# A change to a kernel

A Trainium2 kernel in Tile. Each change is traced through the code before it is run; then its result is given, and at the end why.

## The inputs

From the reference program:

~~~python
D_MODEL = 1024
BATCH = 1
SEQ = 1024
DEPTH = 1
MIX_WIDTH = D_MODEL
HEAD_DIM = 64
N_HEADS = (MIX_WIDTH // 2) // HEAD_DIM
N_KV_HEADS = 2
ATTN_WIDTH = N_HEADS * HEAD_DIM
KV_WIDTH = N_KV_HEADS * HEAD_DIM
CONV_CH = MIX_WIDTH - ATTN_WIDTH
CONV_GROUPS = CONV_CH // HEAD_DIM
CONV_W = 31
IN_WIDTH = ATTN_WIDTH + 2 * KV_WIDTH + 2 * CONV_CH
Q_BLOCK = 128
GRID_W = 64
ROPE_THETA = 10000.0
ROPE_AXIS_DIM = HEAD_DIM // 2
N_KEYS = 128
N_EXPERTS = N_KEYS * N_KEYS
PEER_HEADS = 8
PEER_DQ = 256
PEER_TOPK = 16
TOKEN_CHUNK = 128
EPS = 1e-6
kernel_name = "hybrid_conv_gqa_peer_encoder"
_drawn_inputs = setup_inputs
def setup_inputs(seed: int = 0) -> dict:
    key = jax.random.key(seed)
    ks = jax.random.split(key, 16)
    f32 = jnp.float32
    nrm = lambda k, shp, sc: jax.random.normal(k, shp, f32) * sc
    return {
        "x": nrm(ks[0], (BATCH, SEQ, D_MODEL), 1.0),
        "norm1_g": 1.0 + nrm(ks[1], (D_MODEL,), 0.02),
        "w_in": nrm(ks[2], (D_MODEL, IN_WIDTH), D_MODEL ** -0.5),
        "q_norm_g": 1.0 + nrm(ks[3], (HEAD_DIM,), 0.02),
        "k_norm_g": 1.0 + nrm(ks[4], (HEAD_DIM,), 0.02),
        "conv_dw": nrm(ks[5], (CONV_W, 1, CONV_CH), CONV_W ** -0.5),
        "conv_b": nrm(ks[6], (CONV_CH,), 0.01),
        "conv_ln_g": 1.0 + nrm(ks[7], (CONV_CH,), 0.02),
        "conv_ln_b": nrm(ks[8], (CONV_CH,), 0.01),
        "w_out": nrm(ks[9], (MIX_WIDTH, D_MODEL), MIX_WIDTH ** -0.5),
        "norm2_g": 1.0 + nrm(ks[10], (D_MODEL,), 0.02),
        "peer_wq": nrm(ks[11], (D_MODEL, PEER_HEADS * PEER_DQ), D_MODEL ** -0.5),
        "peer_keys": nrm(ks[12], (2, N_KEYS, PEER_DQ // 2), (PEER_DQ // 2) ** -0.5),
        "peer_u": nrm(ks[13], (N_EXPERTS, D_MODEL), D_MODEL ** -0.5),
        "peer_v": nrm(ks[14], (N_EXPERTS, D_MODEL), 0.3),
        "final_g": 1.0 + nrm(ks[15], (D_MODEL,), 0.02),
    }
def setup_inputs(seed=0):
    import zlib
    import numpy as np
    out = dict(_drawn_inputs(seed))
    spreads = {}
    factors = {'norm1_g': 3.265,
     'q_norm_g': 8.0,
     'k_norm_g': 8.0,
     'conv_b': 14.269,
     'conv_ln_g': 11.79,
     'conv_ln_b': 23.676,
     'norm2_g': 9.994,
     'final_g': 8.215}
    for name, (base, spread) in spreads.items():
        noise = np.random.default_rng([zlib.crc32(name.encode()), seed]).standard_normal(out[name].shape)
        drawn = base * np.exp(spread * noise) if base else spread * noise
        out[name] = __import__('jax').numpy.asarray(drawn.astype(out[name].dtype))
    for name, factor in factors.items():
        out[name] = (out[name] * factor).astype(out[name].dtype)
    return out
~~~

## The kernel

This version passes the check below. Parts that the changes do not touch are left out, as marked.

~~~python
from contextlib import ExitStack
import ml_dtypes
import numpy as np
import concourse.bass as bass
import concourse.tile as tile
from concourse import mybir
F32 = mybir.dt.float32
F32R = mybir.dt.float32r
BF = mybir.dt.bfloat16
I32 = mybir.dt.int32
U32 = mybir.dt.uint32
AF = mybir.ActivationFunctionType
ALU = mybir.AluOpType
AX = mybir.AxisListType
PSUM = bass.MemoryType.PSUM
RIGHT = "right"
DRAM = bass.MemoryType.DRAM
P = 128
D = 1024
T = 1024
NT = T // P
DC = D // P
NH = 8
HD = 64
CW = 31
PAD = (CW - 1) // 2
NCT = 4
# ... lines 28 to 39 left out
WIN = 2
NVI = 3
NO2 = 2
GPE = 1.4
GCOST = 3.0
KT = 2
GLAST = 1
# ... lines 47 to 54 stand in the diff
KB = 2.6
# ... lines 56 to 68 stand in the diff
    V, A, G, PE, SY = nc.vector, nc.scalar, nc.gpsimd, nc.tensor, nc.sync
    def f(ap):
        return ap.bitcast(F32)
    def bc(ap, n, axis):
        s = list(ap.shape)
        return ap.unsqueeze(axis).to_broadcast(s[:axis] + [n] + s[axis:])
    def row(name):
# ... lines 76 to 80 left out
    const = ctx.enter_context(tc.tile_pool(name="const", bufs=1))
    small = ctx.enter_context(tc.tile_pool(name="small", bufs=4))
    dram = ctx.enter_context(tc.tile_pool(name="dram", bufs=1, space=DRAM))
# ... lines 84 to 89 left out
    def rpow(dst, src, n, scale):
        m = small.tile([P, 16], F32, name="rp")
        G.tensor_scalar(m[:, :n], src, scale, EPS, op0=ALU.mult, op1=ALU.add)
        G.tensor_tensor(dst, m[:, :n], mhalf[:, :n], op=ALU.pow)
    def rms_scale(src, junk):
        ss = small.tile([P, 1], F32, name="ss")
        A.activation(junk, src, AF.Square, accum_out=ss[:])
# ... lines 97 to 99 left out
    def split(hi, lo, src, hi_eng=A, lo_eng=V):
        if hi_eng is A:
            A.copy(hi, src)
        else:
            hi_eng.tensor_copy(hi, src)
        lo_eng.tensor_tensor(lo, src, f(hi), op=ALU.subtract)
    def mm3(ps, ah, al, bh, bl, start, stop):
        PE.matmul(ps, ah, bh, start=start, stop=False)
        PE.matmul(ps, ah, bl, start=False, stop=False)
        PE.matmul(ps, al, bh, start=False, stop=stop)
    with ExitStack() as fr:
        qk = fr.enter_context(tc.tile_pool(name="qk", bufs=1))
        Q = qk.tile([P, NT, NH * HD], F32, name="Q")
        KP = qk.tile([P, 2, T], F32R, name="KP")
        VV = qk.tile([P, NT, 2, 2, HD], F32R, name="VV")
        fold = qk.tile([P, HD], F32, name="fold")
        SY.dma_start(fold[:], I["fold"])
        cw = qk.tile([P, NCT, CW], F32, name="cw")
        cvec = qk.tile([P, 3, NCT], F32, name="cvec")
# ... lines 119 to 146 stand in the diff
            def add(self, gen, key, front=False):
                it = (gen, key)
                self.q.insert(0, it) if front else self.q.append(it)
            def adv(self, n):
                while n > 0 and self.q:
                    if next(self.q[0][0], "end") == "end":
                        left.discard(self.q.pop(0)[1])
# ... lines 154 to 160 stand in the diff
            st.enter_context(tc.manual_schedule())
            g1 = a_.tile([P, D], F32, name="g1", tag="w", bufs=12)
            gq = a_.tile([P, 4, HD], F32, name="gq")
            HT = [[a_.tile([P, 4, 512], F32R, name=f"HT{p}_{i}") for i in range(4)] for p in range(2)]
            raws = {}
            def hT(p, dc, t0, n):
                th, o = divmod(t0, 512)
                return HT[p][th * 2 + dc // 4][:, dc % 4, o:o + n]
# ... lines 169 to 180 left out
            order += [("ag", b) for c in (0, 1) for b in (NCT + c, c)]
            order += [("kv", j) for j in range(2)] + [("q", j) for j in range(4)]
            order += [("ag", b) for b in (NCT + 2, 2)]
            ol = dict(i=0)
            def more(n=1):
                for _ in range(n):
# ... lines 187 to 189 left out
            def prep_a(t):
                h = raws[("x", t)]
                rs = rms_scale(h[:], y[1][:])
                V.scalar_tensor_tensor(h[:], h[:], rs[:], g1[:], op0=ALU.mult, op1=ALU.mult)
            def prep_b(t):
                h = raws.pop(("x", t))
                th, o = divmod(t * P, 512)
                for q4 in range(2):
                    pt = ps.tile([P, 4, P], F32, name="ptA", tag="t", bufs=4)
                    for j in range(4):
                        dc = q4 * 4 + j
                        PE.transpose(pt[:, j, :], h[:, dc * P:(dc + 1) * P], ident[:])
                    split(HT[0][th * 2 + q4][:, :, o:o + P], HT[1][th * 2 + q4][:, :, o:o + P], pt[:])
                more()
            WAG, WQ, PA = {}, {}, {}
            def wsplit_ag(b, lo_eng=V):
                raw = raws.pop(("ag", b))
                hl = [a_.tile([P, DC, P], F32R, name="wag", tag="w", bufs=12) for _ in range(2)]
                split(hl[0][:], hl[1][:], raw[:].rearrange("p (c n) -> p c n", c=DC), lo_eng=lo_eng)
                WAG[b] = hl
                more()
            def wsplit_q(kind, j, lo_eng):
                raw = raws.pop((kind, j))
                hl = [a_.tile([P, D], F32R, name=f"w{kind}{p}{j}", tag="w", bufs=12) for p in range(2)]
                split(hl[0][:], hl[1][:], raw[:], lo_eng=lo_eng)
# ... lines 215 to 237 stand in the diff
                per = D // n
                for dc in range(DC):
                    for s3 in range(3):
                        w = WQ[kind, dc // per][(0, 1, 0)[s3]]
                        PE.matmul(p[:, :n], hT((0, 0, 1)[s3], dc, t * P, P), w[:, dc % per * n:(dc % per + 1) * n],
                                  start=dc == 0 and s3 == 0, stop=dc == DC - 1 and s3 == 2)
# ... lines 244 to 249 left out
            def rope_ld(t):
                r = a_.tile([P, 4, HD], F32, name="rope", tag="rope", bufs=3)
                SY.dma_start(r[:, 0:2, :], I["rope"][t])
                RP[t] = r
            def rope_w(t, g0):
                r = RP[t]
                for cs in range(2):
                    V.tensor_tensor(r[:, 2 + cs, :], r[:, cs, :], gq[:, g0 + cs, :], op=ALU.mult)
            def norm1(t, src, nh, tag):
                sq = a_.tile([P, nh * HD], F32, name="sq", tag=tag, bufs=RH if tag == "h" else 3)
                A.activation(sq[:], src, AF.Square)
                ss = small.tile([P, 10], F32, name="ss10")
                V.tensor_reduce(ss[:, :nh], sq[:].rearrange("p (h d) -> p h d", d=HD), axis=AX.X, op=ALU.add)
                rs10 = small.tile([P, 10], F32, name="rs10")
                rpow(rs10[:, :nh], ss[:, :nh], nh, 1.0 / HD)
                NQ[t, nh] = rs10
            def norm2(t, src, nh, tag, dst):
                rs10 = NQ.pop((t, nh))
                rope = RP[t]
                n = a_.tile([P, nh, HD], F32, name="h", tag=tag, bufs=RH if tag == "h" else 3)
                V.tensor_tensor(n[:], src.rearrange("p (h d) -> p h d", d=HD), bc(rs10[:, :nh], HD, 2), op=ALU.mult)
                t2 = a_.tile([P, nh, HD], F32, name="t2", tag=tag, bufs=RH if tag == "h" else 3)
                for half in range(2):
# ... lines 273 to 275 left out
                    V.tensor_tensor(o, i0, bc(i1, nh, 1), op=ALU.mult)
                G.tensor_tensor(n[:], n[:], bc(rope[:, 2, :], nh, 1), op=ALU.mult)
                G.tensor_tensor(dst, n[:], t2[:], op=ALU.add)
            def k1(t):
                norm1(t, PK[t][:, 0:128], 2, "nk")
                v = PK[t][:, 128:256].rearrange("p (k d) -> p k d", k=2)
                split(VV[:, t, :, 0, :], VV[:, t, :, 1, :], v)
            def k2(t):
                kr = a_.tile([P, 2, HD], F32, name="kr", tag="kr", bufs=2)
                norm2(t, PK.pop(t)[:, 0:128], 2, "nk", kr[:])
                KR[t] = kr
            def k3(t):
                kr = KR.pop(t)
                kd = a_.tile([P, 2, 2, HD], F32, name="kd", tag="kd", bufs=1)
                V.tensor_copy(kd[:], bc(kr[:], 2, 2))
                pk = ps.tile([P, 4, P], F32, name="pk", tag="t", bufs=4)
# ... lines 292 to 294 left out
                A.copy(dst, pk[:, 0:2, :])
                V.tensor_tensor(dst[HD:], pk[HD:, 0:2, :], f(dst[HD:]), op=ALU.subtract)
            def q1(t):
                norm1(t, PQ[t][:], 8, "h")
            def q2(t):
                norm2(t, PQ.pop(t)[:], 8, "h", Q[:, t, :].rearrange("p (h d) -> p h d", d=HD))
# ... lines 301 to 309 left out
            wsplit_ag(7, G)
            prep_a(3)
            prep_b(2)
            wsplit_ag(3, G)
            prep_b(3)
            prep_a(4)
            SY.dma_start(cw[:], I["conv_w"])
            SY.dma_start(cvec[:], I["conv_vec"])
            for j, nm in enumerate(["q_norm_g", "k_norm_g"]):
                a = I[nm]
                SY.dma_start(gq[:, 2 * j, :], row(nm))
                for b4 in range(4):
# ... lines 322 to 347 stand in the diff
                        ag_mm(c, th, k)
                        if c == 0 and th == 1:
                            wsplit_ag(1 + 4 * k)
                        if c == 1 and th == 0:
# ... lines 352 to 370 stand in the diff
            def kb(t):
                k2(t)
                RP.pop(t)
            def qa(t):
                rope_w(t, 0)
                q1(t)
# ... lines 377 to 390 left out
            for t in range(NT):
                q_mm(t)
                if t == 0:
                    ka(NT - 1)
                    kb(NT - 2)
                    k3(NT - 3)
                    kb(NT - 1)
# ... lines 398 to 403 stand in the diff
                if t > 1:
                    q2(t - 2)
                if t + 1 < NT:
                    rope_ld(t + 1)
                if t == 2:
                    wsplit_ag(6, V)
                if t == 4:
                    wsplit_ag(2, V)
            for th in range(2):
                for k in (1, 0):
                    ag_mm(2, th, k)
                    if th == 0 and k == 1:
                        qa(NT - 1)
                        q2(NT - 2)
# ... lines 418 to 431 stand in the diff
        g2p = ExitStack()
        g2 = g2p.enter_context(tc.tile_pool(name="g2p", bufs=1, side=RIGHT)).tile([P, D], F32, name="g2")
        with ExitStack() as st:
# ... lines 435 to 442 stand in the diff
            V.tensor_scalar(chalf[:], cvec[:, 1:3, :], 0.5, None, op0=ALU.mult)
            def layernorm_steps(th):
                vv = small.tile([P, 4], F32, name="vv")
                rv = small.tile([P, 4], F32, name="rv")
                s_ = slice(th * 512, th * 512 + 512)
                yield "p"
                pm = side_bank("pm")
                for c in range(NCT):
                    PE.matmul(pm[:], avg[:], y[c][:, s_], start=c == 0, stop=c == NCT - 1)
                for c in range(NCT):
# ... lines 453 to 456 left out
                for t2 in (0, 2):
                    yield "q"
                    qs = {}
                    for t4 in (t2, t2 + 1):
                        qs[t4] = b_.tile([P, 4, P], F32, name="csq", tag="csq", bufs=2)
                        for c in range(NCT):
                            A.activation(qs[t4][:, c, :], y[c][:, th * 512 + t4 * P:th * 512 + t4 * P + P], AF.Square)
                    yield "p"
                    if t2 == 0:
                        pv = side_bank("pv")
                    for t4 in (t2, t2 + 1):
                        for c in range(NCT):
                            PE.matmul(pv[:, 2 * t4:2 * t4 + 2], qs[t4][:, c, :], ones[:, 0:2], start=c == 0, stop=c == NCT - 1)
# ... lines 470 to 473 left out
                dg = b_.tile([P, 4, P], F32, name="dg", tag="csq", bufs=2)
                for t4 in range(4):
                    V.tensor_scalar(dg[:, t4, :], ident[:], rv[:, t4:t4 + 1], None, op0=ALU.mult)
                yield "p"
                pr = side_bank("pr")
                for t4 in range(4):
                    PE.matmul(pr[:, t4 * P:(t4 + 1) * P], ones[:], dg[:, t4, :], start=True, stop=True)
                for c in range(NCT):
                    if c % 2 == 0:
                        yield "q"
                    V.tensor_tensor(y[c][:, s_], y[c][:, s_], pr[:], op=ALU.mult)
                    G.tensor_scalar(y[c][:, s_], y[c][:, s_], chalf[:, 0, c:c + 1], chalf[:, 1, c:c + 1], op0=ALU.mult, op1=ALU.add)
                aux.append(silu_steps(th))
                if th:
                    aux.append(wo_raws())
            def silu_steps(th):
                s_ = slice(th * 512, th * 512 + 512)
                for c in range(NCT + 1):
                    if c < NCT:
                        m = cm_.tile([P, 512], F32, name="th", tag="cm", bufs=2)
                        A.activation(m[:], y[c][:, s_], AF.Tanh)
                    if c > 0:
                        V.scalar_tensor_tensor(y[c - 1][:, s_], mp[:], 1.0, y[c - 1][:, s_], op0=ALU.add, op1=ALU.mult)
                    mp = m
                    yield
            aux = []
            def aux_adv():
                while aux:
                    if next(aux[0], "end") != "end":
                        return
                    aux.pop(0)
            WO = {}
            def wo_split(c):
                WO[c] = [b_.tile([P, D], F32R, name=f"wo{c}{p}", tag="wo", bufs=8)[:] for p in range(2)]
                split(*WO[c], X[:, 4 + c, :], lo_eng=G)
                x_load(4 + c)
            def x_load(t):
                SY.dma_start(X[:, t, :], I["x"][t * P:(t + 1) * P, :])
            def mms(po, mT, c0, n0, cs):
                for c in cs:
                    mm3(po, mT[0][:, c, :], mT[1][:, c, :], WO[c0 + c][0][:, n0:n0 + 512], WO[c0 + c][1][:, n0:n0 + 512],
                        c == 0, c == 3)
            def mixed():
# ... lines 517 to 531 stand in the diff
                    yield "c"
                    V.tensor_tensor(X[:, t, n0:n0 + 512], X[:, t, n0:n0 + 512], po[:], op=ALU.add)
            def outproj_conv():
                mts, pos = {}, {}
                def mk(t):
                    mts[t] = mixed()
                    for c in range(NCT):
                        split(mts[t][0][:, c, :], mts[t][1][:, c, :], y[c][:, t * P:(t + 1) * P])
                def xadd(t):
                    V.tensor_tensor(X[:, t, :], X[:, t, :], pos.pop(t)[:], op=ALU.add)
                seq = [*range(NG, NT), *range(NG)]
                mk(seq[0])
                for j, t in enumerate(seq):
                    if j + 1 < NT:
                        mk(seq[j + 1])
                    pos[t] = ps.tile([P, D], F32, name="pwo", tag="S", bufs=2)
# ... lines 548 to 550 left out
                    if j:
                        xadd(seq[j - 1])
                        if j < 3:
                            junk = b_.tile([P, T], F32, name="Pm", tag="Pm", bufs=2)
                            RS2[seq[j - 1]] = rms_scale(X[:, seq[j - 1], :], junk[:])
                xadd(seq[-1])
            def wo_raws():
                for c in range(4, 8):
                    yield
                    r = cv.tile([P, D], F32, name="wor", tag="hp", bufs=4)
                    SY.dma_start(r[:], I["w_out"][c])
                    WO[c] = r
            def wo_conv():
                for c in range(4, 8):
                    hl = [PT[p][:, c - 4].rearrange("p a b -> p (a b)") for p in range(2)]
                    split(hl[0], hl[1], WO[c][:], lo_eng=V if c % 2 else G)
                    WO[c] = hl
            units = [(t, h) for t in range(NT) for h in range(NH)]
            NU = len(units)
            QD, qT, Pm_, mo_, sums_, S_ = {}, {}, {}, {}, {}, {}
            pend = []
            convq = []
            side = dict(it=None, ln=0)
# ... lines 574 to 580 stand in the diff
                hit = it[1] == s
                if hit:
                    it[1] = next(it[0], None)
                side["it"] = it if it[1] is not None else None
                return hit
            def qd_copy(g):
                t, h = units[4 * g]
                qd = b_.tile([P, 4, 2, HD], F32, name="qd", tag="qd", bufs=1)
                A.copy(qd[:], bc(Q[:, t, h * HD:(h + 4) * HD].rearrange("p (h d) -> p h d", d=HD), 2, 2))
                QD[g] = qd
            def qt_make(g):
                qd = QD.pop(g)
                pt = ps.tile([P, 4, P], F32, name="ptq", tag="pt", bufs=2)
                for j in range(4):
                    PE.transpose(pt[:, j, :], qd[:, j].rearrange("p a b -> p (a b)"), ident[:])
                qh = b_.tile([P, 4, P], F32R, name="qh", tag="qh", bufs=2)
                ql = b_.tile([P, 4, P], F32R, name="ql", tag="ql", bufs=2)
                split(qh[:], ql[:], pt[:])
                qT[g] = (qh, ql)
            def s_mm(u):
                t, h = units[u]
                kv = h // (NH // 2)
                qh, ql = qT[u // 4]
                S = ps.tile([P, T], F32, name="S", tag="S", bufs=2)
# ... lines 605 to 613 left out
            def s_exp(u):
                t, h = units[u]
                S = S_.pop(u)
                if h == 0:
                    sums_[t] = small.tile([P, NH], F32, name="sums")
                mx = MX.pop(u)
                Pm = b_.tile([P, T], F32, name="Pm", tag="Pm", bufs=2)
                A.activation(Pm[:], S[:], AF.Exp, bias=mx[:], accum_out=sums_[t][:, h:h + 1])
                Pm_[u] = Pm
            PT = [b_.tile([P, 4, NT, P], F32R, name=f"PT{p}") for p in range(2)]
            def p_tr(u, q4):
                Pm = Pm_[u] if q4 == 0 else Pm_.pop(u)
                pt = ps.tile([P, 4, P], F32, name="ptP", tag="pt", bufs=2)
                for j in range(4):
                    PE.transpose(pt[:, j, :], Pm[:, (q4 * 4 + j) * P:(q4 * 4 + j + 1) * P], ident[:])
                split(PT[0][:, u % 4, q4 * 4:q4 * 4 + 4, :], PT[1][:, u % 4, q4 * 4:q4 * 4 + 4, :], pt[:])
            OT = {}
            def pv(u):
                t, h = units[u]
                kv = h // (NH // 2)
                op = ps.tile([P, 2 * P + P], F32, name="ot", tag="op", bufs=1)
                ot = op[:, :2 * P].rearrange("p (a q) -> p a q", a=2)
                for kt in range(NT):
                    for p in range(2):
                        PE.matmul(ot, VV[:, kt, kv].rearrange("p a d -> p (a d)"), PT[p][:, u % 4:u % 4 + 2, kt, :],
                                  start=kt == 0 and p == 0, stop=kt == NT - 1 and p == 1)
                os_ = b_.tile([P, 2, P], F32, name="os", tag="os", bufs=1)
                A.copy(os_[:], ot)
                OT[u] = (op, os_)
            def pfold(u):
                t, h = units[u]
                op, os_ = OT.pop(u)
                if h == 0:
                    mo_[t] = b_.tile([P, NH, HD], F32, name="mo", tag="mo", bufs=2)
                fo = op[:, 2 * P:].rearrange("p (h d) -> p h d", d=HD)
                for j in range(2):
                    PE.matmul(fo[:, j, :], os_[:, j, :], fold[:], start=True, stop=True)
                rz = small.tile([P, 2], F32, name="rz")
                V.reciprocal(rz[:], sums_[t][:, h:h + 2])
                V.tensor_tensor(mo_[t][:, h:h + 2, :], fo, bc(rz[:], HD, 2), op=ALU.mult)
                if h == NH - 2:
                    mo = mo_.pop(t)
                    pend.append(outproj(t, mo[:].rearrange("p a b -> p (a b)")))
            for c in range(4):
                SY.dma_start(X[:, 4 + c, :], I["w_out"][c])
            SY.dma_start(g2[:], row("norm2_g"))
            for t in range(4):
                x_load(t)
            qd_copy(0)
            qt_make(0)
            s_mm(0)
            s_mm(1)
# ... lines 666 to 668 left out
            for u in range(NU + 4):
                g = (u + 4) // 4
                def parts(ch):
                    if ch == "0" and u < NU:
                        p_tr(u, 0)
                    elif ch == "1" and u < NU:
                        p_tr(u, 1)
                    elif ch == "e" and u + 1 < NU:
                        s_exp(u + 1)
                    elif ch == "d" and u % 4 == 0 and 4 * g < NU:
                        qd_copy(g)
                    elif ch == "s" and u + 2 < NU:
                        s_mm(u + 2)
                    elif ch == "m" and u + 2 < NU:
                        s_max(u + 2)
                    elif ch == "q" and u % 4 == 1 and 4 * g < NU and (u + 3) // 4 == g:
                        qt_make(g)
                    elif ch == "v" and u % 2 == 0 and 0 < u <= NU:
                        pv(u - 2)
                    elif ch == "f" and u % 2 == 1 and 1 < u <= NU + 1:
                        pfold(u - 3)
                    elif ch == "p":
# ... lines 691 to 710 stand in the diff
            ct_v.adv(1000)
            ct_p.adv(1000)
            while side["ln"] < 2:
                convq.append(layernorm_steps(side["ln"]))
                side["ln"] += 1
            while convq or aux or 7 not in WO:
# ... lines 717 to 720 left out
            while side["it"] is not None or pend:
# ... lines 722 to 732 left out
    gp = ctx.enter_context(tc.tile_pool(name="gp", bufs=1))
    h_ = ExitStack()
    hp_ = h_.enter_context(tc.tile_pool(name="hnp", bufs=1))
    HN = [hp_.tile([P, DC, TD], F32R, name=f"HN{p}") for p in range(2)]
    rp = h_.enter_context(tc.tile_pool(name="rp", bufs=1))
    QB = rp.tile([P, 3, 512], F32, name="QB")
    uu = h_.enter_context(tc.tile_pool(name="uu", bufs=1))
    ph_ = ExitStack()
    psh = ph_.enter_context(tc.tile_pool(name="psH", bufs=1, space=PSUM))
    u_ = ExitStack()
    tk = u_.enter_context(tc.tile_pool(name="tk", bufs=1))
    up = u_.enter_context(tc.tile_pool(name="up", bufs=1))
    psu = u_.enter_context(tc.tile_pool(name="psU", bufs=1, space=PSUM))
    u_.enter_context(tc.manual_schedule())
# ... lines 747 to 755 left out
    def hnorm_a(t, wp, g2):
        h = wp.tile([P, D], F32, name="hn", tag="hn", bufs=2)
        rs = RS2.pop(t) if t in RS2 else rms_scale(X[:, t, :], h[:])
        V.scalar_tensor_tensor(h[:], X[:, t, :], rs[:], g2[:], op0=ALU.mult, op1=ALU.mult)
        if t < NG:
            A.dma_start(HND[t], h[:])
        return h
    def hnorm_b(t, h):
        dst, o = (HG, t * P) if t < NG else (HN, (t - NG) * P)
        for q4 in range(2):
            pt = psu.tile([P, 4, P], F32, name="ptH", tag="g", bufs=2)
            for j in range(4):
                PE.transpose(pt[:, j, :], h[:, (q4 * 4 + j) * P:(q4 * 4 + j + 1) * P], ident[:])
            split(dst[0][:, q4 * 4:q4 * 4 + 4, o:o + P], dst[1][:, q4 * 4:q4 * 4 + 4, o:o + P], pt[:])
# ... lines 770 to 777 left out
    hb = dict(n=0)
# ... lines 779 to 781 left out
    def wsplit(b):
        if b < len(blocks):
            hi = uu.tile([P, DC, P], F32R, name="wqh", tag="uh", bufs=2)
            lo = uu.tile([P, DC, P], F32R, name="wql", tag="ul", bufs=2)
            split(hi[:], lo[:], wst.pop(("raw", b))[:], lo_eng=V if b < 2 * PH else G)
            wst["w", b] = (hi, lo)
    def wmat(b, s):
        p, blk = blocks[b]
        (src, o, t0, n) = passes[p][s]
# ... lines 791 to 793 left out
        for dc in range(DC):
            mm3(pq[:, :N], hi[:, dc, :], lo[:, dc, :], src[0][:, dc, o * P:o * P + N],
                src[1][:, dc, o * P:o * P + N], dc == 0, dc == DC - 1)
        if s == len(passes[p]) - 1:
            wst.pop(("w", b))
    def wevac(b, s):
# ... lines 800 to 802 left out
        A.copy(qt[:, :N], wst.pop(("pq", b, s))[:, :N])
# ... lines 804 to 812 left out
    def wstore(b, s):
        p, blk = blocks[b]
        (src, o, t0, n) = passes[p][s]
        so = QB[:, 2, :].rearrange("p (t n) -> p t n", n=NK)[:, :n, :]
        A.copy(so, wst.pop(("sp", b, s))[:, :n, :])
        A.dma_start(SD[t0:t0 + n, :, blk, :].rearrange("t p n -> p t n"), so)
        stored[p, s, blk] = clk["t"]
    stored = {}
    clk = dict(t=0.0)
# ... lines 822 to 840 left out
    def top16(items, n):
        rs = []
        for src, vals, idx in items:
            V.max(vals[:, 0:8], src)
        for src, vals, idx in items:
            V.max_index(idx[:, 0:8], vals[:, 0:8], src)
        for src, vals, idx in items:
            r = tk.tile([P, NK], F32, name="mr", tag="mr", bufs=2)
            V.match_replace(r[:, :n], vals[:, 0:8], src, NEG)
            rs.append(r)
        for (src, vals, idx), r in zip(items, rs):
            V.max(vals[:, 8:16], r[:, :n])
        for (src, vals, idx), r in zip(items, rs):
# ... lines 854 to 866 left out
    def topk2(t):
# ... lines 868 to 870 left out
        V.tensor_scalar(xf[:, 0], xf[:, 0], float(NK), None, op0=ALU.mult)
        cs = tk.tile([P, PH, NCAND], F32, name="cs", tag="cs", bufs=1)
        ci = tk.tile([P, PH, NCAND], F32, name="ci", tag="ci", bufs=1)
        for (dst, src) in ((cs, v), (ci, xf)):
            o = 0
            a = 0
            while a < KK:
# ... lines 878 to 881 left out
                G.tensor_tensor(dst[:, :, o:o + na * nb].rearrange("p h (a b) -> p h a b", a=na),
                                bc(src[:, 0, :, a:b], nb, 3), bc(src[:, 1, :, 0:nb], na, 2), op=ALU.add)
# ... lines 884 to 895 left out
        A.activation(d[:], d[:], AF.Exp)
        e = tk.tile([P, PH, KK], F32, name="e", tag="e", bufs=1)
        eqs = {}
        def diff(hd):
            if hd < PH:
                eqs[hd] = tk.tile([P, KK, NCAND], F32, name="eq", tag="eq", bufs=2)
                io = iota[:, :NCAND].unsqueeze(1).to_broadcast([P, KK, NCAND])
                G.tensor_tensor(eqs[hd][:], bc(pf[:, hd, :], NCAND, 2), io, op=ALU.subtract)
# ... lines 904 to 906 left out
        for hd in range(PH):
            eq = eqs.pop(hd)
            V.scalar_tensor_tensor(eq[:], eq[:], 0.0, bc(ci[:, hd, :], KK, 1), op0=ALU.is_equal, op1=ALU.mult)
            V.tensor_reduce(e[:, hd, :], eq[:], axis=AX.X, op=ALU.add)
# ... lines 911 to 913 left out
        V.tensor_reduce(z[:], d[:], axis=AX.X, op=ALU.add)
# ... lines 915 to 917 left out
        g = pool.tile([P, PH * KK], F32, name=f"g{t}" if t < NG else "g", **({} if t < NG else dict(tag="g", bufs=1)))
        V.tensor_tensor(g[:].rearrange("p (h k) -> p h k", h=PH), d[:], bc(rz[:], KK, 2), op=ALU.mult)
        ei = pool.tile([P, PH * KK], I32, name=f"ei{t}" if t < NG else "ei", **({} if t < NG else dict(tag="ei", bufs=1)))
# ... lines 921 to 924 left out
        else:
# ... lines 926 to 931 left out
            V.tensor_tensor(ii, fi[:], fi[:], op=ALU.mult)
# ... lines 933 to 941 left out
            for b in range(4):
                r = slice(b * 32, b * 32 + 32)
                for y, a in enumerate((fi, qi, ii)):
                    A.copy(L[y * 32:y * 32 + 32, b, 0:2, :], a[r, :, :])
                yield HOLD
                for y in range(3):
                    A.copy(L[y * 32:y * 32 + 32, b, 2, :], gs[r, y, :])
# ... lines 949 to 952 left out
    gs_ = dict(g=0, prep=0, ev=0, diff=0)
# ... lines 954 to 964 left out
    def gprep(g):
        d1, d2 = dsq.pop(g)
        o2 = gb.tile([P, 4, NK], F32, name="o2", tag="o2", bufs=NO2)
        A.activation(o2[:], d2[:], AF.Relu, bias=1.0)
        o1 = gb.tile([P, 4, NK], F32, name="o1", tag="o1", bufs=2)
        A.activation(o1[:], d1[:], AF.Relu)
# ... lines 971 to 977 left out
    def gevac(g):
        pg = gps.pop(g)
        b, q = divmod(g, TB // 4)
        if q == 0:
            gblk[b] = [gb.tile([P, NK // GQ, TB], F32, name="gblk", tag="gblk", bufs=NGB) for _ in range(GQ)]
        w = NK // GQ
        for k in range(GQ):
            A.copy(gblk[b][k][:, :, q * 4:q * 4 + 4].rearrange("p i t -> p t i"), pg[:, :, k * w:k * w + w])
        if q == TB // 4 - 1:
            for k in range(GQ):
                A.dma_start(GD[b, :, k * w:k * w + w, :], gblk[b][k][:])
            gblk.pop(b)
    class Gather:
        def __init__(self):
# ... lines 992 to 997 left out
            self.ps = None
# ... lines 999 to 1010 left out
        def to_psum(self, ps):
            self.ps = ps
            if self.nc < self.limit:
                ph, t, k = self.seq[self.nc]
                if k:
                    A.copy(ps, X[:, t, :] if ph else self.h(t))
        def issue(self):
            ph, t, k = self.seq[self.ni]
            if self.slots is None:
                rows = [rp.tile([P, NG, D], F32, name="rows", tag="HG", bufs=2) for _ in range(2)]
                self.slots = [r[:, j, :] for r in rows for j in range(NG)]
            r = self.slots.pop(0)
            G.indirect_dma_start(out=r, out_offset=None, in_=I["peer_v" if ph else "peer_u"],
# ... lines 1024 to 1033 left out
        def adv(self, n=1):
            for _ in range(n):
                if not self.ready():
                    return
                self.fill()
                ph, t, k = self.seq[self.nc]
                r = self.rows.pop(self.nc)
                self.nc += 1
                ps = self.ps
                if ph == 0:
                    h = self.h(t) if ps is None else ps
                    if k == 0:
                        self.hh[t] = gp.tile([P, P], F32, name=f"hh{t}")
                        if ps is not None:
                            self.stage(t)
                            A.copy(ps, self.staged[t])
                            self.slots.append(self.staged.pop(t))
                    jk = QB[:, 2, :].bitcast(BF)
                    V.scalar_tensor_tensor(jk, r, 1.0, h, op0=ALU.mult, op1=ALU.mult,
                                           accum_out=self.hh[t][:, k:k + 1])
                else:
                    if k == 0:
                        aa = gp.tile([P, P], F32, name=f"aa{t}")
                        A.activation(aa[:], self.hh[t][:], AF.Gelu_apprx_tanh)
                        V.tensor_tensor(aa[:], aa[:], gg[t][:], op=ALU.mult)
                        self.aa[t] = aa
                    xt = X[:, t, :]
                    if k == 0 and ps is not None:
                        A.copy(ps, xt)
                    to = xt if ps is None else ps
                    V.scalar_tensor_tensor(to, r, self.aa[t][:, k:k + 1], to, op0=ALU.mult, op1=ALU.add)
                    if k == P - 1 and ps is not None:
                        A.copy(xt, ps)
                self.slots.append(r)
                if ph and k == P - 4 and t + 1 < NG and ps is not None:
                    self.stage(t + 1)
# ... lines 1070 to 1082 left out
    def HE(i):
        return G if i in UI and UI[i] <= KM else A
    def usplit(i):
# ... lines 1086 to 1088 left out
        split(uh[:], ul[:], raw[:], hi_eng=HE(i), lo_eng=V if i in UI and UI[i] > KM else G)
        UW[i] = (uh, ul)
    def useg(i, hps, d0, d1):
        uh, ul = UW[i]
        for dc in range(d0, d1):
            for st3 in range(3):
                for j, (a, b) in enumerate(segs):
                    PE.matmul(hps[:, j, :b - a], (uh, uh, ul)[st3][:, dc, :], HN[(0, 1, 0)[st3]][:, dc, a:b],
                              start=dc == 0 and st3 == 0, stop=dc == DC - 1 and st3 == 2)
        if d1 == DC:
            UW.pop(i)
    def gelu_(hps, pool, bufs):
        ho = pool.tile([P, TD], F32, name="ho", tag="ho", bufs=bufs)
        A.activation(ho[:].rearrange("p (a b) -> p a b", a=len(segs)), hps[:, :len(segs), :SW], AF.Gelu_apprx_tanh)
        return ho
    korder = [3, 4, 5, 0, 6, 7, 1, 2]
    ks = dict(n1=0, n2=0, gen=None, ld=0, credit=0.0, last="")
# ... lines 1106 to 1136 left out
    def k_gat():
        if not ks.get("gat") or not gat.ready():
            return None
        gat.adv(1)
        return GCOST
    def kstep():
# ... lines 1143 to 1145 left out
        for nm, fn in order:
            c = fn()
# ... lines 1148 to 1188 left out
    ust = dict(i=0, seg=0, hps=None, prev=None)
    def ustep():
# ... lines 1191 to 1197 left out
        sg = ust["seg"]
        if sg == 0:
            ust["hps"] = hbank([P, 2, 512], "hps")
        useg(US[i], ust["hps"], 2 * sg, 2 * sg + 2)
        if sg == 1 and ust["prev"] is not None:
            ho = gelu_(ust["prev"], up, 1)
            SY.dma_start(HDm[i - 1], ho[:])
        if sg == 1 and i < KM:
# ... lines 1206 to 1214 left out
    with tc.tile_pool(name="wp", bufs=1) as wp:
# ... lines 1216 to 1224 left out
        for j, t in enumerate(order):
# ... lines 1226 to 1230 left out
            if j >= NA - 1:
                for _ in range(2):
# ... lines 1233 to 1235 left out
    gb = u_.enter_context(tc.tile_pool(name="gb", bufs=1))
# ... lines 1237 to 1260 left out
    with ExitStack() as vs:
        vp = vs.enter_context(tc.tile_pool(name="vp", bufs=1))
        gat.slots += [vp.tile([P, D], F32, name="rx", tag="rx", bufs=NROW)[:] for _ in range(NROW)]
        psv = vs.enter_context(tc.tile_pool(name="psV", bufs=1, space=PSUM))
        gf = None
        fq = []
        def final(t):
            o = gat.slots.pop(0)
            fq.append((t, o, rms_scale(X[:, t, :], o)))
            if len(fq) > FD:
                final2()
        def final2():
            t, o, rs = fq.pop(0)
            V.scalar_tensor_tensor(o, X[:, t, :], rs[:], gf, op0=ALU.mult, op1=ALU.mult)
            SY.dma_start(out[t * P:(t + 1) * P, :], o)
            gat.slots.append(o)
# ... lines 1277 to 1294 left out
        def vsplit(i):
# ... lines 1296 to 1298 left out
            split(vh[:], vl[:], raw[:], lo_eng=G)
            CH[i] = (vh, vl)
        hfree = [vp.tile([P, TD], F32, name=f"ho{j}")[:] for j in range(2)]
        hfree.append(QB[:, 0:2, :].rearrange("p a b -> p (a b)")[:, :TD])
# ... lines 1303 to 1306 left out
        def amake1(i):
            ho = HO[i]
            for hf in range(2):
                o = ho[:, hf * HT_:(hf + 1) * HT_].rearrange("p (b t) -> p b t", t=TB)
                V.tensor_tensor(o, o, gl[i - i % GCH, hf][:, :, i % GCH, :], op=ALU.mult)
            ah = vp.tile([P, TD], F32R, name="ah", tag="ah", bufs=WIN + 1)
            A.copy(ah[:], ho)
            AL[i] = ah
        def amake2(i):
# ... lines 1316 to 1319 left out
            hfree.append(ho)
        def uhalf(i, hf, ps, d0=0, d1=DC):
            a, b = segs[hf]
            uh, ul = UW[i]
            for dc in range(d0, d1):
                for st3 in range(3):
                    PE.matmul(ps[:, :b - a], (uh, uh, ul)[st3][:, dc, :], HN[(0, 1, 0)[st3]][:, dc, a:b],
                              start=dc == 0 and st3 == 0, stop=dc == DC - 1 and st3 == 2)
# ... lines 1328 to 1331 left out
        def ugelu(ho, hf, ps):
            a, b = segs[hf]
            A.activation(ho[:, a:b], ps[:, :b - a], AF.Gelu_apprx_tanh)
# ... lines 1335 to 1340 left out
        ug = dict(g=0, split=0, load=0, ps=None)
        def uahead():
            m = ug["g"] // 4
            if ug["split"] < min(m + 2, len(ulist)):
                usplit(ulist[ug["split"]])
                ug["split"] += 1
# ... lines 1347 to 1349 left out
        def ugroup():
# ... lines 1351 to 1354 left out
            if ug["split"] <= m:
                uahead()
            if d == 0:
                ug["ps"] = ubank()
            uhalf(i, hf, ug["ps"], d * DC // 2, (d + 1) * DC // 2)
            if d == 1:
                if hf == 0:
                    HO[i] = hfree.pop(0)
                ugelu(HO[i], hf, ug["ps"])
# ... lines 1364 to 1369 left out
        def rotate(w, i, wide):
# ... lines 1371 to 1376 left out
            for c in todo:
                ah, al, vh, vl = *AL[c], *CH[c]
                mm3(pr, ah[:, t * P:(t + 1) * P], al[:, t * P:(t + 1) * P], vh[:, n:n + 512],
                    vl[:, n:n + 512], c == todo[0], c == i)
            V.tensor_tensor(X[:, NG + t, n:n + 512], X[:, NG + t, n:n + 512], pr, op=ALU.add)
        ga = psv.tile([P, D], F32, name="ga")
        vs.enter_context(tc.manual_schedule())
# ... lines 1384 to 1406 left out
        def accum(i, js):
            ah, al, vh, vl = *AL[i], *CH[i]
            for j in js:
                t, n = pers[j]
                mm3(acc[j][:], ah[:, t * P:(t + 1) * P], al[:, t * P:(t + 1) * P], vh[:, n:n + 512],
# ... lines 1412 to 1511 left out
~~~

## The check

Each version is built for the chip and then run in the instruction-level simulator with its race detector on. The run must end, and the outputs must be finite and agree with the reference within bounds. A version can fail by a data race, a semaphore race, a deadlock, NaN or inf, wrong values, a read of memory that it has not written, or a refusal by the build. The simulator fills memory that was never written with NaN and refuses most reads of bytes that still belong to an earlier tile. Tile gives a tile its slot at its first write; tiles of one tag take their slots in the order in which the code first writes them, while other ready work may be reordered; a deadlock over slots is found when the kernel is built.

## Change 1, to the kernel above

~~~diff
--- before.py
+++ after.py
@@ -47,8 +47,8 @@
 FD = 2
 HOLD = -1.0
 ORD = "c01esmdqvpf"
-AV1 = 2
-AV0 = 1
+ORD2 = "c01pesmdcqvpf"
+AV0 = 2
 GQ = 4
 NGB = 5
 NS = 2
@@ -56,13 +56,13 @@
 NROW = 1
 RB = 2
 RH = 4
-CP1 = 3
-CP3 = 2
-AP1 = 1
+CP1 = 2
+CP2 = 1
+CP3 = 1
 AP0 = 2
-CV1 = 6
-CV2 = 3
-CV3 = 6
+CV1 = 7
+CV2 = 4
+CV3 = 5
 def peer_block(tc, I, out):
     nc = tc.nc
     ctx = ExitStack()
@@ -119,28 +119,28 @@
         y = [qk.tile([P, T], F32, name=f"y{c}") for c in range(NCT)]
         cv = fr.enter_context(tc.tile_pool(name="cv", bufs=4))
         cm_ = fr.enter_context(tc.tile_pool(name="cm", bufs=1))
+        psT = fr.enter_context(tc.tile_pool(name="psT", bufs=1, space=PSUM))
         hp = [None] * NCT
-        def taps_v(c, o):
-            yo = y[c][:, o:o + 512]
-            V.tensor_scalar(yo, hp[c][:, o:o + 512], cw[:, c, 0:1], cvec[:, 0, c:c + 1], op0=ALU.mult, op1=ALU.add)
+        def side_bank(name):
+            return psT.tile([P, 512], F32, name=name, tag="x", bufs=1)
+        def taps_v(c, o, n=512):
+            yo = y[c][:, o:o + n]
+            ac = side_bank("ac")[:, :n]
+            V.tensor_scalar(ac, hp[c][:, o:o + n], cw[:, c, 0:1], cvec[:, 0, c:c + 1], op0=ALU.mult, op1=ALU.add)
             yield
             for w in range(1, CW):
-                V.scalar_tensor_tensor(yo, hp[c][:, w + o:w + o + 512], cw[:, c, w:w + 1], yo, op0=ALU.mult, op1=ALU.add)
+                V.scalar_tensor_tensor(ac if w < CW - 1 else yo, hp[c][:, w + o:w + o + n], cw[:, c, w:w + 1], ac,
+                                       op0=ALU.mult, op1=ALU.add)
                 yield
-        def taps_p(c, o):
-            yo = y[c][:, o:o + 512]
-            G.tensor_scalar(yo, hp[c][:, o:o + 512], cw[:, c, 0:1], cvec[:, 0, c:c + 1], op0=ALU.mult, op1=ALU.add)
+        def taps_p(c, o, n=512):
+            yo = y[c][:, o:o + n]
+            G.tensor_scalar(yo, hp[c][:, o:o + n], cw[:, c, 0:1], cvec[:, 0, c:c + 1], op0=ALU.mult, op1=ALU.add)
             yield
             for w in range(1, CW):
                 m = cm_.tile([P, 512], F32, name="cm", tag="cm", bufs=2)
-                src = hp[c][:, w + o:w + o + 512]
-                if alone["on"]:
-                    G.tensor_scalar(m[:], src, cw[:, c, w:w + 1], 0.0, op0=ALU.mult, op1=ALU.add)
-                else:
-                    A.activation(m[:], src, AF.Copy, scale=cw[:, c, w:w + 1])
-                G.tensor_tensor(yo, yo, m[:], op=ALU.add)
+                G.tensor_scalar(m[:, :n], hp[c][:, w + o:w + o + n], cw[:, c, w:w + 1], 0.0, op0=ALU.mult, op1=ALU.add)
+                G.tensor_tensor(yo, yo, m[:, :n], op=ALU.add)
                 yield
-        alone = dict(on=False)
         class Steps:
             def __init__(self):
                 self.q = []
@@ -154,7 +154,10 @@
                     else:
                         n -= 1
         ct_v, ct_p = Steps(), Steps()
-        left = {(c, o) for c in range(NCT) for o in (0, 512)}
+        left = set()
+        def taps(q, fn, c, o, n=512, front=False):
+            left.add((c, o))
+            q.add(fn(c, o, n), (c, o), front)
         with ExitStack() as st:
             a_ = st.enter_context(tc.tile_pool(name="A", bufs=1))
             ps = st.enter_context(tc.tile_pool(name="psA", bufs=2, space=PSUM))
@@ -215,23 +218,22 @@
                 WQ[kind, j] = hl
                 more()
             def ag_mm(c, th, k):
-                if k == 1:
-                    PA[c, th] = ps.tile([P, 2, 512], F32, name="pa", tag="big", bufs=2)
+                PA[c, th, k] = ps.tile([P, 512], F32, name="pa", tag="big", bufs=3)
                 w = WAG[k * NCT + c]
                 for dc in range(DC):
-                    mm3(PA[c, th][:, k, :], w[0][:, dc, :], w[1][:, dc, :],
+                    mm3(PA[c, th, k][:], w[0][:, dc, :], w[1][:, dc, :],
                         hT(0, dc, th * 512, 512), hT(1, dc, th * 512, 512), dc == 0, dc == DC - 1)
             def ag_sg(c, th):
                 sg = y[2][:, th * 512:(th + 1) * 512]
-                A.activation(sg, PA[c, th][:, 1, :], AF.Sigmoid)
-                PA[c, th] = (PA[c, th], sg)
+                A.activation(sg, PA.pop((c, th, 1))[:], AF.Sigmoid)
+                PA[c, th] = sg
             def ag_mul(c, th):
-                pa, sg = PA.pop((c, th))
+                pa, sg = PA.pop((c, th, 0)), PA.pop((c, th))
                 if th == 0:
                     hp[c] = cv.tile([P, T + 2 * PAD], F32, name=f"hp{c}", tag="hp")
                     V.memset(hp[c][:, :PAD], 0.0)
                     V.memset(hp[c][:, PAD + T:], 0.0)
-                V.tensor_tensor(hp[c][:, PAD + th * 512:PAD + (th + 1) * 512], pa[:, 0, :], sg, op=ALU.mult)
+                V.tensor_tensor(hp[c][:, PAD + th * 512:PAD + (th + 1) * 512], pa[:], sg, op=ALU.mult)
             PK, PQ, NQ, KR = {}, {}, {}, {}
             def proj(kind, t, n):
                 p = ps.tile([P, 512], F32, name=f"p{kind}", tag="t", bufs=4)
@@ -322,26 +324,26 @@
                     SY.dma_start(gq[:, 2 * j + 1, b4 * 16:b4 * 16 + 16],
                                  bass.AP(tensor=a.tensor, offset=a.offset + (b4 ^ 1) * 16, ap=[[0, P], [1, 16]]))
             ag_mm(3, 0, 1)
+            ag_sg(3, 0)
             prep_b(4)
             prep_a(5)
             prep_a(6)
             ag_mm(3, 0, 0)
             prep_b(5)
             prep_a(7)
-            ag_sg(3, 0)
             prep_b(6)
             prep_b(7)
             ag_mul(3, 0)
             V.tensor_scalar(gq[:, 0:2, :], gq[:, 0:2, :], HD ** -0.5, None, op0=ALU.mult)
             ag_mm(3, 1, 1)
+            ag_sg(3, 1)
             wsplit_ag(4, G)
             ag_mm(3, 1, 0)
-            ag_sg(3, 1)
             wsplit_ag(0, G)
             ag_mul(3, 1)
             WAG.pop(3), WAG.pop(7)
             for o in (0, 512):
-                ct_v.add(taps_v(3, o), (3, o))
+                taps(ct_v, taps_v, 3, o)
             for c in (0, 1):
                 for th in range(2):
                     for k in (1, 0):
@@ -352,19 +354,20 @@
                             wsplit_q("kv", 1 - k, (V, G)[k])
                         if c == 1 and th == 1:
                             wsplit_q("q", 1 - k, (V, G)[k])
-                        ct_v.adv(1)
                         if k == 0:
+                            ag_mul(c, th)
+                        else:
                             ag_sg(c, th)
-                            ag_mul(c, th)
-                        ct_v.adv(CV1 - 1)
-                        ct_p.adv(CP1 - th)
+                        ct_v.adv(CV1)
+                        ct_p.adv(CP1)
                 WAG.pop(c), WAG.pop(c + 4)
                 if c == 0:
-                    for o in (0, 512):
-                        ct_p.add(taps_p(0, o), (0, o))
+                    taps(ct_p, taps_p, 0, 0)
+                    taps(ct_p, taps_p, 0, 512, 256)
                 else:
-                    ct_v.add(taps_v(1, 0), (1, 0), True)
-                    ct_v.add(taps_v(1, 512), (1, 512))
+                    taps(ct_v, taps_v, 1, 0)
+                    taps(ct_v, taps_v, 1, 512)
+                    taps(ct_v, taps_v, 0, 768, 256)
             def ka(t):
                 rope_w(t, 2)
                 k1(t)
@@ -398,6 +401,7 @@
                 else:
                     qa(t - 1)
                     ct_v.adv(CV2)
+                    ct_p.adv(CP2)
                 if t == 1:
                     k3(NT - 2)
                     k3(NT - 1)
@@ -418,14 +422,14 @@
                         ct_v.adv(1)
                         q2(NT - 1)
                     if k == 0:
+                        ag_mul(2, th)
+                    else:
                         ag_sg(2, th)
-                        ag_mul(2, th)
                     if th == 0 or k == 1:
                         ct_v.adv(CV3)
-                    if th == 0:
                         ct_p.adv(CP3)
-            ct_p.add(taps_p(2, 0), (2, 0), True)
-            ct_v.add(taps_v(2, 512), (2, 512))
+            taps(ct_p, taps_p, 2, 0)
+            taps(ct_v, taps_v, 2, 512)
         xp = ctx.enter_context(tc.tile_pool(name="xp", bufs=1, side=RIGHT))
         X = xp.tile([P, NT, D], F32, name="X")
         RS2 = {}
@@ -435,8 +439,6 @@
             b_ = st.enter_context(tc.tile_pool(name="B", bufs=1))
             ps = st.enter_context(tc.tile_pool(name="psB", bufs=1, space=PSUM))
             st.enter_context(tc.manual_schedule())
-            def side_bank(name):
-                return ps.tile([P, 512], F32, name=name, tag="x", bufs=1)
             avg = b_.tile([P, P], F32, name="avg")
             V.memset(avg[:], 1.0 / 512)
             chalf = b_.tile([P, 2, NCT], F32, name="chalf")
@@ -517,15 +519,15 @@
                 return [b_.tile([P, 4, P], F32R, name=f"mT{p}", tag=f"mT{p}", bufs=2) for p in range(2)]
             def outproj(t, src):
                 yield "p"
-                pt = ps.tile([P, 4, P], F32, name="pmT", tag="x", bufs=1)
+                pt = side_bank("pmT")[:].rearrange("p (a b) -> p a b", a=4)
                 for j in range(4):
                     PE.transpose(pt[:, j, :], src[:, j * P:(j + 1) * P], ident[:])
                 yield "c"
                 mT = mixed()
-                split(mT[0][:], mT[1][:], pt[:])
+                split(mT[0][:], mT[1][:], pt)
                 for n0 in (0, 512):
                     yield "p"
-                    po = ps.tile([P, 512], F32, name="pwo", tag="x", bufs=1)
+                    po = side_bank("pwo")
                     mms(po[:], mT, 0, n0, (0, 1))
                     yield "p"
                     mms(po[:], mT, 0, n0, (2, 3))
@@ -574,7 +576,7 @@
             def slot(s):
                 it = side["it"]
                 if it is None:
-                    if not pend and not convq:
+                    if ct_v.q or not pend and not convq:
                         return
                     it = (convq or pend).pop(0)
                     it = [it, next(it)]
@@ -691,20 +693,15 @@
                         return slot("p")
                     elif ch == "c":
                         slot("c")
-                for ch in ORD:
-                    r = parts(ch)
-                    if ch == "p":
-                        busy = r
-                alone["on"] = True
-                ct_p.adv(AP1 if busy else AP0)
-                alone["on"] = False
+                for ch in (ORD2 if len(pend) + len(convq) > 1 and not ct_v.q else ORD):
+                    parts(ch)
+                ct_p.adv(AP0)
                 if u in (1, 3, 5, 7):
                     wo_split(u // 2)
-                if not convq and not aux:
-                    ct_v.adv(AV1 if busy else AV0)
+                ct_v.adv(AV0)
                 aux_adv()
                 for th in range(2):
-                    if side["ln"] == th and not any(o == th * 512 for _, o in left):
+                    if side["ln"] == th and not any(o // 512 == th for _, o in left):
                         convq.append(layernorm_steps(th))
                         side["ln"] += 1
                 slot("q")
~~~

### Trace

1. The diff, hunk by hunk.
- Constants: `AV1`, `AP1` go; `ORD2` and `CP2` arrive; `AV0=2`; `CP1=2`, `CP3=1`; `CV1,CV2,CV3 = 7,4,5`.
- Taps: new PSUM pool `psT`, tag `x`, bufs=1. `taps_v` accumulates in a `side_bank` tile, and both taps functions take a width `n`. `taps_p` uses only G, and `alone` is gone.
- `left` starts empty, and `taps()` fills it and queues the work.
- `ag_mm`: one `big` tile per (c, th, k), bufs=3; `ag_sg` and `ag_mul` are rekeyed.
- Prelude and c loop: sigmoid moved after the k=1 product. Channel 0 is split into columns 0:512 and 512:768 on `ct_p`, 768:1024 on `ct_v`. No tap is put at the front any more.
- q loop: `ct_p.adv(CP2)`. c=2 loop: sigmoid and multiply re-placed, `ct_p.adv` regrouped, (2,0) and (2,512) appended.
- Phase B: `side_bank` uses `psT`; `pmT` and `pwo` go through it.
- `slot`: no new side item while `ct_v.q` is non-empty.
- Unit loop: `ORD2` or `ORD`, `ct_p.adv(2)`, `ct_v.adv(2)`, and the `o // 512` test.

2. PSUM space. Phase A: `big` 3 + `t` 4 + `x` 1 = 8 banks. Phase B: `S` 2x2 + `pt` 2 + `op` 1 + `x` 1 = 8 banks. Both fit the eight banks of 2 KiB per partition, and every new tile is one bank or less.

3. Are the operands of `taps_v` legal? `ac` is fp32 and is the only PSUM tensor input of each `scalar_tensor_tensor`; `hp` is in SBUF. The Trainium skill's PSUM page allows VectorE 4-byte writes and at most one PSUM tensor input. The first `tensor_scalar` writes all n columns before w=1 reads them. At w=30 the output is `yo`. G never touches `ac`. Closed.

4. Indices. For (0,768,n=256) the last read is columns 798:1054, and `hp` has 1054. Channel 0 is covered by 0:512, 512:768 and 768:1024. In `left`, (0,768) gives 768//512 = 1, the right half. Closed.

5. `PA`. The k=1 trip runs `ag_mm`, then `ag_sg`, which pops (c,th,1) and stores (c,th). The k=0 trip pops (c,th,0) and (c,th). In code order at most one `big` tile is live. The scratch half of y[2] is read by `ag_mul` before the next sigmoid on that half, and taps of channel 2 are queued after `ag_mul(2, 1)`. Closed.

6. Can two users of the single `x` slot overlap? `ct_v` runs one generator at a time, with no front insertion, so each `ac` gets its last read at w=30 before the next `ac` is first written. In phase B a side item starts only under `if ct_v.q or not pend and not convq: return` falling through. Nothing is added to `ct_v` in phase B. So `pmT`, `pwo`, `pm`, `pv` and `pr` never come between writes and reads of an `ac`. Closed by that guard.

7. Tag `cm`, bufs=2. `silu_steps` holds a tile across a yield. Could `taps_p` take tiles meanwhile? (2,0) is now last in `ct_p`, and `layernorm_steps(0)` needs it gone from `left`, so `ct_p` is empty before any silu. `wo_raws` reuses `hp` slots only after layernorm 1, when every tap is done. Closed.

8. What does the guard delay? `outproj(t)` holds the only later read of `mo_[t]`: `PE.transpose(pt[:, j, :], src[...])` after its first "p". `mo` has bufs=2. `mo_[t]` is first written in `pfold(8t)`, at u = 8t+3. `pend.append` happens at `pfold(8t+6)`, at u = 8t+9. So mo_[0] is written at u=3 and appended at 9; mo_[1] is written at 11 and appended at 17; mo_[2] is first written at u=19. Outproj(0) must issue its transposes no later than the "p" of u=19, which stands before "f" in both orders. Is `ct_v` empty by then?

9. Count `ct_v`. A `taps_v` generator yields 1+30 = 31 times whatever n is. Queued: (3,0), (3,512), (1,0), (1,512), (0,768), (2,512) = 6 x 31 = 186 steps. Printed advances before phase B: the c loop 8 x 7 = 56; the q loop t=1..7, 7 x 4 = 28; the c=2 loop 1 + 3 x 5 = 16. Sum 100, leaving 86, less whatever left-out lines 377 to 390 advance. The queue does not run dry on printed advances: 62-56 = 6, then 99-28-16 = 55, then 86 with (2,512).

10. Phase B removes 2 per unit. Before the "p" of u=19 there are 19 advances, 38 steps, and the pop needs one call more after the last yield. So at most 37 steps may remain at the start of phase B. The printed lines leave 86, which drains at about u=43. The left-out lines would have to advance at least 49. At `CV2` per trip for eight kv trips that is 32, leaving 54 and a drain near u=27, still too late. Only about 6 or 7 per trip would do, and a kv product has half the columns of a q product, whose trip gets 4. Those lines are not shown; the rest is firm.

11. Consequence with the queue still full at u=19. `slot("p")` returns at `ct_v.q`. `pfold(16)` runs `V.tensor_tensor(mo_[t][:, h:h + 2, :], ...)` for mo_[2], which needs a slot. Both slots belong to mo_[0] and mo_[1], whose readers sit in `pend`, later in the order of the manual schedule. The V write waits for PE transposes of mo_[0]. PE reaches those only after later units, whose products need V's `split` results from behind the blocked write. That is a cycle over slots, found when the kernel is built. In the version before, `slot` tested only `pend` and `convq`, so outproj(0) began at u=10.

12. Would the later backlog also bind? Printed `ct_p` is 93 steps less 8+7+3 = 18, leaving 75, so (2,0) ends near u=37 and both layernorms are queued about together. `convq` goes before `pend`. At about 5 units each, outproj(4), appended at u=41, would start near u=49 to 51 against its limit of u=51. `ORD2` gives a second "p" per unit. This is tight but fits on the printed steps, if `ct_v` drained in time.

13. Weighing. PSUM space, operands, tap coverage, the `x` slot and tags `cm`, `hp` close. The remaining fault is the new `ct_v.q` guard against `mo` bufs=2: with 86 printed steps left against 37 allowed, mo_[2] finds no slot at u=19. Only a large advance in left-out lines 377 to 390 would avoid it. The forecast is a slot deadlock at build, with a real chance of a pass resting on those lines.

Verdict before the run: it deadlocks (chance of passing: 40 in 100).

### Result

The version deadlocked.

~~~text
DeadlockException: Deadlock detected!
Tile wor_4856 (needed by I-4857, InstDMACopy from kernel.py::563) is waiting for a slot of tag 'hp' of pool 'cv' (bufs=4); all of that tag's slots are held by hp0_506, hp2_1687, wor_4818, wor_4837.
Tile mo_2723 (needed by I-2728, InstTensorTensor from kernel.py::655) is waiting for a slot of tag 'mo' (without tag= or offset=, a tile's tag is its name) of pool 'B' (bufs=2); all of that tag's slots are held by mo_1973, mo_2354.
Tile ot_2762 (needed by I-2763, InstMatmult from kernel.py::640) is waiting for a slot of tag 'op' of pool 'psB' (bufs=1); all of that tag's slots are held by ot_2673.
If the tiles on a line above must be live at the same time, raise bufs= for their tag or give some of them another tag.
  line 1505, in kernel: with tile.TileContext(nc) as tc:
~~~

## Trying a fix

Steps 8 to 11 found it: `mo_2723` is mo_[2], blocked by `mo_1973` and `mo_2354`, bufs=2; `ot_2762` and `wor_4856` wait behind it. From 86 printed steps, the drain before u=19 needs 87 calls. `AV0 = 2` gives 38 in 19 units; 5 gives 95.

~~~diff
--- before.py
+++ after.py
@@ -49,5 +49,5 @@
 ORD = "c01esmdqvpf"
 ORD2 = "c01pesmdcqvpf"
-AV0 = 2
+AV0 = 5
 GQ = 4
 NGB = 5
~~~

The 87th call falls in u=17, so outproj(0) can issue its transposes at u=18, before mo_[2] is written at u=19; `ct_v.q` still guards the `x` slot. No space is added. The risk is the backlog: both layernorms are queued near u=37 and outproj(4) must start by u=51, with some yields unprinted. Left-out advances of `ct_p` could also put a layernorm ahead of outproj(0). A pass is likelier than not. Chance of passing: 77 in 100.

The patched version deadlocked.

~~~text
DeadlockException: Deadlock detected!
Tile mo_4389 (needed by I-4394, InstTensorTensor from kernel.py::655) is waiting for a slot of tag 'mo' (without tag= or offset=, a tile's tag is its name) of pool 'B' (bufs=2); all of that tag's slots are held by mo_3601, mo_4003.
Tile ot_4424 (needed by I-4425, InstMatmult from kernel.py::640) is waiting for a slot of tag 'op' of pool 'psB' (bufs=1); all of that tag's slots are held by ot_4337.
If the tiles on a line above must be live at the same time, raise bufs= for their tag or give some of them another tag.
  line 1505, in kernel: with tile.TileContext(nc) as tc:
~~~

### A second try, on top of the first

The first fault is gone and a later one, which it hid, now shows. By the spacing of the tile numbers, `mo_4389` is likely mo_[6], first written at u=51, and `mo_3601` and `mo_4003` likely mo_[4] and mo_[5]. The printed `ct_p` steps end at u=37 and queue both layernorms at once, as `AP0 = 2` and the appended (2,0) bring about. `(convq or pend).pop(0)` then takes both before outproj(4), which is appended at u=41 and must transpose by u=51. A layernorm needs at least three `q` slots on printed lines and likely more, at one per unit; two in a row evidently pass u=51. `ot_4424` waits behind the blocked `pfold`. A third `mo` buffer costs 2 KiB in an SBUF that the printed tiles nearly fill, so a waiting outproj has to go first.

~~~diff
--- before.py
+++ after.py
@@ -579,5 +579,5 @@
                     if ct_v.q or not pend and not convq:
                         return
-                    it = (convq or pend).pop(0)
+                    it = (pend or convq).pop(0)
                     it = [it, next(it)]
                 hit = it[1] == s
~~~

At most one layernorm can now stand before a waiting outproj, which has ten units from its append to its last safe transpose. At about seven units per layernorm and five per outproj the backlog recovers. Layernorm 1 would start near u=49 and end near u=56, with its silu and `w_out` loads done before the left-out loop after the units. Risks are a layernorm longer than ten units and what that loop expects; a pass is likelier than not. Chance of passing: 76 in 100.

The patched version passed the check.

The run confirms that the two patches together pass the check; they were not run on a chip. They cure the cycle by issuing earlier, and give up the paced `AV0 = 2` and the layernorms' first turn. The swap was not run without `AV0 = 5`. "has to go first" is stronger than the runs show: no third `mo` buffer and no other way of sharing turns between `pend` and `convq` was run. Which `mo` tiles were meant, and "about seven units per layernorm", were guesses resting on left-out lines.

## Why change 1 failed

The rule is the message's: when all of a tag's slots are held, its new tile waits until one of them is released. Unless another of the tag's slots is released first, a reader that stands later in the order can release its slot only if its own engine reaches it without needing the blocked write; here PE stops at the `op` slot before it reaches the transposes of outproj(0). Before the change `slot` tested only `pend` and `convq`, so outproj(0) could begin at u=10.

The second fault follows the same rule with another delay. Deferred items share one side channel, so an item's wait includes everything chosen before it. An outproj has ten units between its append and the write that needs its slot. Two layernorms in a row, the first perhaps already running at the append, likely lasted past that write. With `pend` first, at most the one layernorm already running stands before a waiting outproj.

On a chip. The build stops while the instructions are being ordered, so no program exists and nothing reaches a chip.

The trace in hindsight. The forecast was right. Steps 8 to 11 decided it. Step 11 is inexact in "whose products need V's `split` results": the stop the message reports is the single `op` slot, because the blocked multiply still reads `fo` when pv(18) asks for it. Step 10's "Only about 6 or 7 per trip would do" is off by one: over eight trips 6 gives 48, and 49 are needed, so 7. Step 10 also rested on left-out advances; the result settles that they did not empty the queue in time. Step 12 named the second danger and its limit, u=51, but its "about 5 units each" was a guess. With `AV0 = 5` the first wait was gone and a later `mo` tile still found no slot, so "This is tight but fits" did not hold. The patched version passes with `pend` taken first.

To carry over. When a change delays the start of deferred work, find the tile each deferred item still holds, count how many accumulate before the first item runs, and compare that with the tag's bufs. Then repeat the count for every later point where other work is chosen ahead of a waiting item.
